# A change to a kernel

A Trainium2 kernel in raw Bass. Each change is traced through the code before it is run; then its result is given, and at the end why.

## The inputs

From the reference program:

~~~python
D_MODEL = 1024
BATCH = 1
SEQ = 256
DEPTH = 2
MEM_LEN = 256
HEAD_DIM = 64
LRU_WIDTH = 256
LRU_BLOCKS = 4
LRU_BLOCK = LRU_WIDTH // LRU_BLOCKS
CONV_WIDTH = 4
LRU_C = 8.0
FOX_HEADS = 8
FOX_WIDTH = FOX_HEADS * HEAD_DIM
RET_HEADS = 4
RET_WIDTH = RET_HEADS * HEAD_DIM
MIX_WIDTH = LRU_WIDTH + FOX_WIDTH + RET_WIDTH
SPLIT_SIZES = (LRU_WIDTH, LRU_WIDTH, FOX_WIDTH, FOX_WIDTH, FOX_WIDTH, FOX_HEADS, RET_WIDTH, RET_WIDTH, RET_WIDTH, RET_WIDTH)
IN_WIDTH = sum(SPLIT_SIZES)
CROSS_HEADS = 4
CROSS_HEAD_DIM = D_MODEL // CROSS_HEADS
D_FF = ((8 * D_MODEL + 3 * 256 - 1) // (3 * 256)) * 256
Q_BLOCK = 128
RET_CHUNK = 128
ROPE_THETA = 10000.0
EPS = 1e-6
DEPTH_2 = 1
D_MIX = D_MODEL
N_HEADS = 8
N_KV_HEADS = 2
D_ATTN = N_HEADS * HEAD_DIM
D_KV = N_KV_HEADS * HEAD_DIM
WINDOW = 128
BLOCK = 128
D_GMLP = D_MIX - D_ATTN
CHUNK = 128
N_GMLP_GROUPS = 8
GMLP_GROUP_DIM = D_GMLP // N_GMLP_GROUPS
D_IN = D_ATTN + 2 * D_KV + 2 * D_GMLP
N_EXPERTS = 16
CAPACITY_FACTOR = 2
def setup_inputs(seed=0):
    out = dict(first_inputs(seed))
    for name, value in second_inputs(seed + 1).items():
        if name != "x":
            out[name + "_2"] = value
    return out
def setup_inputs(seed=0):
    import zlib
    import numpy as np
    out = dict(_drawn_inputs(seed))
    spreads = {}
    factors = {'b_rg': 8.0,
     'b_ig': 8.0,
     'post_ffn_g': 3.208,
     'b_ada_2': 6.329,
     'norm_pre_mix_2': 3.564,
     'norm_post_mix_2': 4.075,
     'sink_2': 64.0,
     'sgu_ln_g_2': 21.609,
     'sgu_ln_b_2': 200.0,
     'b_s_2': 5.673,
     'norm_out_attn_2': 5.071,
     'norm_out_gmlp_2': 5.338,
     'norm_post_ffn_2': 4.462}
    for name, (base, spread) in spreads.items():
        noise = np.random.default_rng([zlib.crc32(name.encode()), seed]).standard_normal(out[name].shape)
        drawn = base * np.exp(spread * noise) if base else spread * noise
        out[name] = __import__('jax').numpy.asarray(drawn.astype(out[name].dtype))
    for name, factor in factors.items():
        out[name] = (out[name] * factor).astype(out[name].dtype)
    return out
~~~

## The kernel

This version passes the check below. Parts that the changes do not touch are left out, as marked.

~~~python
from contextlib import ExitStack
import math
import numpy as np
import concourse.bass as bass
from concourse import mybir
F32 = mybir.dt.float32
I32 = mybir.dt.int32
F32R = mybir.dt.float32r
ALU = mybir.AluOpType
ACT = mybir.ActivationFunctionType
AX = mybir.AxisListType
EPS = 1e-6
# ... lines 13 to 22 left out
for _n, _k in (("mem", 8), ("npm2", 8), ("noa2", 4), ("nog2", 4), ("npf2", 8), ("b_ada", 48), ("b_s", 8),
# ... lines 24 to 46 left out
NW = 4
# ... lines 48 to 67 left out
    def at(self, *name):
        family, n = self.value.get(name, (name[0], 1)) if self.first else self.value[name]
        return self.sem(family), n
# ... lines 71 to 75 left out
class Banks:
# ... lines 77 to 79 left out
    def begin(self):
        self.next, self.held, self.n = 0, {}, [0] * 4
    def take(self, name, hold):
        i = self.next % 4
        while i in self.held.values():
            i = (i + 1) % 4
        self.next = i + 1
# ... lines 87 to 105 left out
FILL = {("mix", 0): (("k", 0), ("k", 1), ("k", 2), ("k", 3)), ("post_mix", 0): (("v", 0), ("v", 1), ("v", 2), ("v", 3)),
        ("post_cross", 0): (("k", 0), ("k", 1)), ("post_ffn", 0): (("k", 2), ("k", 3)),
        ("mix", 1): (("v", 0), ("v", 1), ("v", 2)), ("post_mix", 1): (("v", 3),), ("post_cross", 1): (), ("post_ffn", 1): ()}
class Beside:
    def __init__(self):
        self.lanes = [[], []]
    def add(self, *jobs, lane=0):
        self.lanes[lane].extend(jobs)
    def step(self, n=1):
        for _ in range(n):
            for jobs in self.lanes:
                if jobs:
                    try:
                        next(jobs[0])
                    except StopIteration:
                        jobs.pop(0)
    def finish(self, job):
        while any(job in jobs for jobs in self.lanes):
# ... lines 124 to 132 left out
def memory(nc, ctx):
    M = Memory()
    def sb(name, shape, dt=F32, at=ctx):
        return at.enter_context(nc.sbuf_tensor(name, shape, dt))
    M.PS = ctx.enter_context(nc.psum_tensor("PS", [128, 8, 512], F32))
    C1, N1 = sb("C1", [128, NCONST + 512 + 3584]), sb("N1", [128, 4096])
    M.CST, M.AD = C1[:, 0:NCONST], [C1[:, NCONST + 256 * i:NCONST + 256 + 256 * i] for i in range(2)]
    J1 = C1[:, NCONST + 512:NCONST + 512 + 3584]
    M.ID = M.CST[:, 0:128]
    M.XN, M.GA = (N1[:, 2048 * i:2048 * i + 2048].rearrange("p (a b) -> p a b", a=2) for i in range(2))
    M.PP = [J1[:, 512 * i:512 + 512 * i] for i in range(3)]
    M.PQ = [J1[:, 1536 + 512 * i:2048 + 512 * i] for i in range(2)]
    M.JK = J1[:, 2560:3584]
    M.DG, M.D2, M.D3 = (M.JK[:, 256 * i:256 * i + 256] for i in range(1, 4))
    M.TEMP = [M.D2, M.D3, M.JK[:, 0:256]]
    M.SQ = M.JK[:, 256:768]
    M.PT = sb("PT", [128, PC["n"]])
    M.X = sb("X", [128, 2, 1024])
    M.WR = sb("WR", [128, 8, 16])
    M.T = sb("T", [128, 288])
    M.CSN = sb("CSN", [128, 4, 32])
    M.WF = sb("WF", [128, 8, 8])
    M.ONE = sb("ONE", [128, 8], F32R)
    M.FH, M.FL = (sb(n, [128, 64], F32R)[:, 0:64].rearrange("p (a b) -> p a b", a=8) for n in ("FH", "FL"))
    with ExitStack() as first:
        M.S = sb("S", [128, 10240], F32, first)
        M.BD = sb("BD", [128, 4, 128], F32, first)
        M.MEM = [sb(n, [128, 8, 256], F32R, first) for n in ("MEMh", "MEMl")]
        M.HT = [sb(n, [128, 8, 256], F32R, first) for n in ("HTh", "HTl")]
        M.W = sb("W", [128, 2048 * NW], F32, first)
        M.WH = [sb(f"WH{i}", [128, 2048], F32R, first) for i in range(2)]
        M.WL = [sb(f"WL{i}", [128, 2048], F32R, first) for i in range(2)]
        M.MX = [sb(n, [128, 8, 256], F32R, first) for n in ("MXh", "MXl")]
    M.XS = sb("XS", [128, 8, 512])
    M.XP = [sb(f"XP{i}", [128, 2, 1024], F32R) for i in range(2)]
    M.SEL = sb("SEL", [128, 2, 512], F32R)
    sb("under", [128, 1024])
    WB = sb("WB", [128, BIG * 5])
    M.SLG = sb("SLG", [128, 2, 512])
    M.HF = N1[:, 0:2048].rearrange("p (a b) -> p a b", a=8)
    M.YA = N1[:, 0:2048].rearrange("p (a b) -> p a b", a=2)
    M.W1 = N1[:, 2048:3072].rearrange("p (a b) -> p a b", a=4)
    M.PLACE = [(10240 + BIG * i, 10240 + BIG * i + BIG) for i in range(5)]
    M.PLACE.insert(1, None)
    M.BIG = [WB[:, BIG * i:BIG * i + BIG] for i in range(5)]
# ... lines 178 to 183 left out
    M.GB = view(9216, 1024)
    M.XN1, M.XE = view(7168, 2, 1024), view(2048, 2, 1024)
    M.QT, M.KT, M.V = view(0, 4, 256), view(1024, 4, 256), view(2048, 2, 512)
    M.XC, M.LY = view(3072, 2, 256), view(3584, 2, 256)
    M.A1, M.A2, M.A3, M.A4 = (view(4096 + 512 * i, 2, 256) for i in range(4))
    M.LX = view(5120, 2, 259)
    M.RQ, M.RK, M.RV, M.RG = (view(6144 + 512 * i, 2, 256) for i in range(4))
    M.QR, M.KR, M.S1 = view(8192, 2, 256), view(8704, 2, 256), view(9216, 2, 256)
    M.R1, M.R2 = (v.rearrange("p (t h f) -> p t h f", t=2, h=4) for v in (M.DG, M.D2))
    M.ZF = [v[0:8, :] for v in (M.DG, M.D2, M.D3, M.JK[:, 0:256])]
    M.CN = M.MX[0][0:72, 6, :]
    M.ANG = M.S[:, 9216:9280].rearrange("p (t f) -> p t f", t=2)
    M.TURNS = M.S[:, 9280:9344].rearrange("p (t f) -> p t f", t=2)
    M.REST = M.S[:, 9344:9472].rearrange("p (s t f) -> p s t f", s=2, t=2)
    M.CQ, M.TMP = view(0, 8, 256), view(0, 2, 1024)
    M.CV, M.CK = M.XN, N1[:, 2048:4096].rearrange("p (a b) -> p a b", a=8)
    M.A = [view(512 * i, 2, 256) for i in range(2)]
    M.AW = [view(3072 + 2048 * i, 8, 256) for i in range(2)]
    M.K2, M.V2 = view(1024, 2, 256), view(1536, 2, 128)
    M.VG, M.UG = view(1792, 2, 512), view(2816, 2, 512)
    M.G1, M.G2 = view(3840, 2, 512), view(4864, 2, 512)
    M.WS, M.LN = view(5888, 8, 128), view(6912, 2, 512)
    M.AT, M.GM = view(7936, 2, 512), view(8960, 2, 512)
    M.HD = [view(4096 + 704 * i, 704) for i in range(2)]
    M.HH = [view(5504 + 704 * i, 22, 32) for i in range(2)]
    M.SG = [view(6912 + 256 * i, 256) for i in range(2)]
    M.R4 = two(M.D3)
    M.DN = [view(8192 + 1024 * i, 2, 512) for i in range(2)]
    M.small, at = {}, 0
# ... lines 213 to 217 left out
        M.small[name] = M.T[:, at:at + n]
        at += n
    return M
def tensor_program(e, C):
    up, at, same, M = C.sig.up, C.sig.at, C.sig.same, C.M
    PS, HT, MX, MEM, X, S = M.PS, M.HT, M.MX, M.MEM, M.X, M.S
# ... lines 224 to 241 left out
    def unit(name, l, kind, n, off=0):
        m = C.units.add(name, l, kind, n, off)
        i = m % 2
        e.wait_ge(*at("low", m))
        a = 8 if kind == "cols" else 2
        return m, [x[i][:, :].rearrange("p (a b) -> p a b", a=a) for x in (M.WH, M.WL)]
    def proj_t(name, l, n, src, to, off=0, norm=None):
        m, u = unit(name, l, "cols", n, off)
        ps = two(take(to, hold=True))
        for j in range(2):
            for k in range(8):
                if norm and j == 0 and k % 2 == 0:
                    e.wait_ge(*at("biased_low", k + 1) if norm == ("mix2",) else free("turn", norm, k))
                ins = mm3(ps[:, j, :], part(u, slice(None), k, slice(128 * j, 128 * j + 128)), part(src, slice(None), k),
# ... lines 256 to 261 left out
    def proj_r(name, l, n, src, to, off=0):
        m, u = unit(name, l, "cols", n, off)
        ps = two(take(to, hold=True))
        for j in range(2):
            for k in range(8):
                ins = mm3(ps[:, j, :], part(src, slice(None), k, slice(128 * j, 128 * j + 128)), part(u, slice(None), k),
# ... lines 268 to 273 left out
    def y_unit(name, l, n, src, y, of=None, start=False, last=False):
        m, u = unit(name, l, "rows", n)
        for t in range(2):
            for h in range(2):
                for k in range(2):
                    if start and k == 0 and of:
                        e.wait_ge(*at("yfree", *of, t, h))
                    ins = mm3(PS[:, 2 * t + h, :], part(src, slice(None), k, slice(128 * t, 128 * t + 128)),
                              part(u, slice(None), k, slice(512 * h, 512 * h + 512)), start and k == 0, last and k == 1)
                if last and not (t and h):
                    ins.then_inc(*up("yfull", *y, t, h))
            if t:
                ins.then_inc(*up("unit", m))
            beside.step()
        if last:
            same(("yfull", *y, 1, 1), ("unit", m))
            same(("y", *y), ("unit", m))
        return m
    def out_unit(name, l, n, y, **kw):
        return y_unit(name, l, n, part(MX, slice(None), slice(2 * n, 2 * n + 2)), y, **kw)
    def turning(name, srcs, chunks):
        for k0 in range(0, chunks, 2):
            ps = two(take(("turn", name, k0)))
            for k in range(2):
                for t in range(2):
                    o, i = ps[:, k, 128 * t:128 * t + 128], srcs[t][:, 128 * (k0 + k):128 * (k0 + k) + 128]
# ... lines 300 to 307 stand in the diff
    def pre_norm(name, eighths=False):
        for t in range(2):
            e.wait_ge(*at("scaled_first", name, t))
            for k0 in range(0, 8, 2):
                use = ("turn", name, k0)
                if eighths or k0 == 4:
                    e.wait_ge(*at("scaled_second", name, t))
                if t == 0:
                    take(use, hold=True)
                ps = two(PS[:, 4 + C.banks.uses[use][0], :])
                for k in range(k0, k0 + 2):
                    i = M.XE[:, t, :].rearrange("p (q k) -> p k q", k=8)[:, k, :] if eighths else M.XN1[:, t, 128 * k:128 * k + 128]
                    ins = e.transpose(ps[:, k - k0, 128 * t:128 * t + 128], i, M.ID)
                if t:
                    ins.then_inc(*up("full", *use))
                    drop(use)
    def fill(l, kind, n):
        if kind == "k":
            proj_t("w_ck", l, n, MEM, ("k", l, n))
        else:
            proj_r("w_cv", l, n, MEM, ("v", l, n))
    def norm_after(place, name, layer):
# ... lines 330 to 335 left out
        nrm = norming(name)
        next(nrm)
        for u in units[:-1]:
            fill(layer, *u)
        beside.add(nrm)
        fill(layer, *units[-1])
        beside.finish(nrm)
# ... lines 343 to 356 left out
    def mixer(l):
        def forget():
# ... lines 359 to 361 left out
            for k in range(8):
                ins = mm3(ps[0:8, 0:256], (M.FH[:, k, :], M.FL[:, k, :]), part(HT, slice(None), k), k == 0, k == 7)
# ... lines 364 to 366 left out
            yield
            yield
        def parameters():
            for _ in range(8):
                yield
        def recurrence():
            for _ in range(4):
                yield
            e.wait_ge(*at("bd", l))
            e.wait_ge(*at("conv", l))
            for g in range(2):
                ps = two(take(("gate", l, g)))
                for c in range(2):
                    ins = mm(ps[:, c, :], M.BD[:, 2 * g + c, :], M.XC[:, c, :], True, True)
                ins.then_inc(*up("full", "gate", l, g))
                yield
            for _ in range(6):
                yield
        proj_t("w_in", l, 0, HT, ("lx", l), norm=("mix", l))
# ... lines 386 to 392 stand in the diff
        proj_t("w_in", l, 4, HT, ("kk", l, 0))
        proj_r("w_in", l, 6, HT, ("vv", l, 0))
        beside.finish(fg)
        def scores(h):
            c, po = h // 2, 64 * (h % 2)
            ps = PS[:, 0, :]
            if h:
                e.wait_ge(*at("sc_out", l, h - 1))
            elif l:
                e.wait_ge(*at("yfree", "ffn", l - 1, 0, 0))
            if h % 4 == 0:
                e.wait_ge(*free("q", l, h // 4))
                e.wait_ge(*free("kk", l, h // 4))
            if h == 0:
                e.wait_ge(*at("forget", l))
                e.wait_ge(*at("one_hot"))
            one = M.ONE[0:72, h:h + 1].broadcast_to([72, 128])
            for t in range(2):
                o, nk = ps[:, 0:128] if t == 0 else ps[:, 128:384], 128 * (t + 1)
# ... lines 412 to 414 left out
        def turned(h):
# ... lines 416 to 419 left out
            elif l:
                e.wait_ge(*at("yfree", "ffn", l - 1, 0, 1))
# ... lines 422 to 425 left out
        def values(h):
# ... lines 427 to 430 left out
            elif h % 2 == 0 and l:
                e.wait_ge(*at("yfree", "ffn", l - 1, 1, c))
# ... lines 433 to 469 left out
        proj_t("w_in", l, 3, HT, ("q", l, 1))
        heads(1)
        proj_t("w_in", l, 5, HT, ("kk", l, 1))
        heads(2)
        proj_r("w_in", l, 7, HT, ("vv", l, 1))
        heads(3)
        proj_r("w_in", l, 8, HT, ("rq", l), off=8)
        heads(4)
        proj_r("w_in", l, 9, HT, ("rk", l), off=8)
        heads(5)
        proj_r("w_in", l, 10, HT, ("rv", l), off=8)
        heads(6)
        proj_r("w_in", l, 11, HT, ("rg", l), off=8)
        heads(7)
        if l == 0:
            beside.finish(memory)
            e.wait_ge(*free("turn", ("mem",), 6))
        f0, f1, *late = FILL[("mix", l)]
# ... lines 488 to 490 left out
        for w, src in (("tq", M.RQ), ("tk", M.RK)):
            for _ in turning((w, l), [src[:, 0, :], src[:, 1, :]], 2):
# ... lines 493 to 497 left out
        y = ("mix", l)
# ... lines 499 to 522 left out
    def cross(l):
        def query(n):
            proj_t("w_cq", l, n, HT, ("cq", l, n), norm=("cross", l) if n == 0 else None)
# ... lines 526 to 556 left out
        y = ("cross", l)
        query(0)
        for i in range(6):
# ... lines 560 to 565 left out
            if i >= 4:
                e.wait_ge(*free("co", l, i - 4))
                out_unit("w_co", l, i - 4, y, of=("mix", l), start=i == 4)
# ... lines 569 to 571 left out
                C.units.order.append(("ada", 12 * l + i - 1))
        e.wait_ge(*free("co", l, 2))
        out_unit("w_co", l, 2, y)
        e.wait_ge(*free("co", l, 3))
        out_unit("w_co", l, 3, y, last=True)
    def ffn(l):
        y = ("ffn", l)
        def down(n):
            e.wait_ge(*at("hid", l, n))
            i = n % 4
            m = y_unit("w_down", l, n, part(MX, slice(None), slice(2 * i, 2 * i + 2)), y, of=("cross", l), start=n == 0, last=n == 10)
            same(("down", l, n), ("unit", m))
        for n in range(11):
            proj_t("w_gate", l, n, HT, ("g", l, n), norm=("ffn", l) if n == 0 else None)
            ada_sum(12 * l + n)
            proj_t("w_up", l, n, HT, ("u", l, n))
            if n > 1:
                down(n - 2)
            if n < 10:
                C.units.order.append(("ada", 12 * l + n + 2))
        down(9)
        ada_sum(12 * l + 11)
        down(10)
    pre_norm(("mix", 0))
    for l in range(2):
        mixer(l)
        norm_after(("post_mix", l), ("cross", l), l)
        cross(l)
        norm_after(("post_cross", l), ("ffn", l), 1)
        ffn(l)
        if l == 0:
            norm_after(("post_ffn", 0), ("mix", 1), 1)
    def second():
        pre_norm(("mix2",))
        for n in range(2):
            proj_t("w_in_2", 0, n, HT, ("q2", n), norm=("mix2",) if n == 0 else None)
        m, u = unit("w_in_2", 0, "cols", 2)
        ps = take(("kv2",))
        for k in range(8):
            mm3(ps[:, 0:256], part(u, slice(None), k, slice(0, 128)), part(HT, slice(None), k), k == 0, k == 7)
        for t in range(2):
            for k in range(8):
                ins = mm3(ps[:, 256 + 128 * t:384 + 128 * t], part(HT, slice(None), k, slice(128 * t, 128 * t + 128)),
                          part(u, slice(None), k, slice(128, 256)), k == 0, k == 7)
        ins.then_inc(*up("unit", m))
# ... lines 617 to 654 left out
        for j, (name, n) in enumerate((("v", 0), ("v", 1), ("u", 0), ("u", 1))):
            proj_r("w_in_2", 0, (5, 6, 3, 4)[j], HT, (name + "g", n))
# ... lines 657 to 668 left out
        for _ in turning(("gm",), [M.GM[:, 0, :], M.GM[:, 1, :]], 4):
# ... lines 670 to 673 left out
        out_unit("w_out_2", 0, 2, y, of=("ffn", 1), start=True)
        e.wait_ge(*at("scaled", ("at",), 0))
        for _ in turning(("at",), [M.AT[:, 0, :], M.AT[:, 1, :]], 4):
# ... lines 677 to 794 left out
def scalar_program(e, C):
    up, at, M, K = C.sig.up, C.sig.at, C.M, C.M.small
    PS, HT, MX, MEM, X = M.PS, M.HT, M.MX, M.MEM, M.X
# ... lines 798 to 802 left out
    def par(name, i=0, n=1):
        a = PC[name][0] + i
        return M.PT[:, a:a + n]
    def high(m):
        e.wait_ge(*at(f"w{m % NW}", m))
        if m >= 2:
            e.wait_ge(*at("unit", m - 2))
        e.activation(M.WH[m % 2][:, :], M.W[:, 2048 * (m % NW):2048 * (m % NW) + 2048], ACT.Copy).then_inc(*up("high", m))
        done.add(m)
    def ahead():
# ... lines 813 to 815 left out
    def early():
        m = here + 1
        if m < len(units) and m not in done:
            high(m)
    def unit(between=None, *args):
        nonlocal here
        ahead()
        here += 1
        if between:
            between(*args)
        beside.step(2)
    def full(*use):
        e.wait_ge(*at("full", *use))
        i, _ = C.banks.uses[use]
        return PS[:, 4 + i, :]
    def squares(name, src, ready):
        for t in range(2):
            for h in range(2):
                e.wait_ge(*at(*ready, t, h))
                e.activation(M.XN1[:, t, 512 * h:512 * h + 512], src[:, t, 512 * h:512 * h + 512], ACT.Square, scale=1.0 / 32,
                             accum_out=K["ss4"][:, 2 * t + h:2 * t + h + 1]).then_inc(*up("sq", name, t, h))
    def scaled(name, src=X, dst=M.XN1):
        for t in range(2):
            e.wait_ge(*at("rstd", name, t))
            e.activation(dst[:, t, 512:1024], src[:, t, 512:1024], ACT.Copy, scale=K["rs"][:, t:t + 1]).then_inc(
                *up("scaled_second", name, t))
    def turning(name, dst, first, chunks, gain):
        for k0 in range(0, chunks, 2):
            ps = two(full("turn", name, k0))
            for k in (k0, k0 + 1):
# ... lines 846 to 855 stand in the diff
            pass
    def post_squares(y, src=None):
        for t in range(2):
            for h in range(2):
                e.wait_ge(*at("yfull", *y, t, h))
                if t or h:
                    e.wait_ge(*at("ysq", *y, *((t, 0) if h else (0, 1))))
                i = PS[:, 2 * t + h, :] if src is None else src[:, t, 512 * h:512 * h + 512]
                e.activation(M.SQ, i, ACT.Square, scale=1.0 / 32, accum_out=K["ss4"][:, 2 * t + h:2 * t + h + 1]).then_inc(
                    *up("ysq", *y, t, h))
    def fill_out(l, kind, n):
        if kind == "k":
            e.activation(M.CK[:, 2 * n:2 * n + 2, :], two(full("k", l, n)), ACT.Copy).then_inc(*freed("k", l, n))
        else:
            e.activation(M.CV[:, :, 256 * n:256 * n + 256], two(full("v", l, n)), ACT.Copy).then_inc(*freed("v", l, n))
    def norm_after(place, nrm, layer):
        units = FILL[place]
        if len(units) < 2:
            early()
            next(nrm)
# ... lines 876 to 878 left out
            run_all(nrm)
            return
        unit()
        next(nrm)
# ... lines 883 to 886 left out
        beside.add(nrm)
        unit()
        fill_out(layer, *units[-1])
        beside.finish(nrm)
    def parameters():
        e.wait_ge(*at("par"))
        for l in range(2):
            e.activation(K["sp2"][:, 2 * l:2 * l + 2], par(f"lam{l}", 0, 2), ACT.Abs).then_inc(*step("act_step"))
# ... lines 895 to 901 left out
        e.activation(K["cs"], par("c", 0, 8), ACT.Tanh, scale=0.5).then_inc(*up("c_tanh"))
# ... lines 903 to 909 left out
    def mixer(l):
# ... lines 911 to 948 left out
            yield
            yield
            e.wait_ge(*at("a_sq", l))
            e.activation(flat(M.A3), flat(M.A3), ACT.Sqrt).then_inc(*up("a_root", l))
            yield
            yield
            yield
            yield
            e.wait_ge(*at("lru_out", l))
            e.activation(MX[0][:, 0:2, :], M.A2, ACT.Copy).then_inc(*up("lru_high", l))
        def q_out(n):
            e.activation(M.QT[:, 2 * n:2 * n + 2, :], two(full("q", l, n)), ACT.Copy, scale=0.125).then_inc(*freed("q", l, n))
        def k_out(n):
            e.activation(M.KT[:, 2 * n:2 * n + 2, :], two(full("kk", l, n)), ACT.Copy).then_inc(*freed("kk", l, n))
        def v_out(n):
            e.activation(M.V[:, :, 256 * n:256 * n + 256], two(full("vv", l, n)), ACT.Copy).then_inc(*freed("vv", l, n))
        unit()
        unit()
        e.activation(M.LY, two(full("ly", l)), ACT.Copy).then_inc(*freed("ly", l))
# ... lines 968 to 974 stand in the diff
        unit()
        k_out(0)
        unit()
        v_out(0)
        beside.finish(fg)
        def scores(h):
            P = M.PP[(12 * l + h) % 3]
            e.wait_ge(*at("nmx", l, h))
            for t in range(2):
                o, c = (P[:, 0:128], P[:, 128:384])[t], 2 * h + t
                ins = e.activation(o, o, ACT.Exp, bias=K["nmx"][:, c:c + 1], accum_out=K["sms"][:, c:c + 1])
            ins.then_inc(*up("exp", l, h))
        def turned(h):
            e.wait_ge(*at("pt", l, h))
            if h >= 2:
                e.wait_ge(*at("pv", l, h - 2))
            e.activation(M.PQ[h % 2][:, 0:384], PS[:, 1, 0:384], ACT.Copy).then_inc(*up("pt_out", l, h))
            if h == 7:
                C.sig.same(("yfree", "heads", l, 0, 1), ("pt_out", l, h))
# ... lines 994 to 1025 left out
        e.activation(M.S1, ps, ACT.Tanh, scale=0.5).then_inc(*up("rg_tanh", l))
        f0, f1, *late = FILL[("mix", l)]
        if l == 0:
            beside.finish(memory)
# ... lines 1030 to 1039 left out
        next(last)
# ... lines 1041 to 1047 left out
    def cross(l):
# ... lines 1049 to 1067 left out
        def values(h):
            ps = two(full("co", l, h))
            if h == 0:
                e.wait_ge(*at("y", "mix", l))
# ... lines 1072 to 1086 left out
    def ffn(l):
        for n in range(11):
            A, i = M.A[n % 2], n % 4
            unit()
            unit()
            g = two(full("g", l, n))
            if n >= 2:
                e.wait_ge(*at("hid", l, n - 2))
            e.activation(flat(A), flat(g), ACT.Tanh, scale=0.5).then_inc(*up("f_tanh", l, n))
            if n > 1:
                unit()
            e.wait_ge(*free("u", l, n))
            if n < 4:
                e.wait_ge(*at("y", "cross", l))
            else:
                e.wait_ge(*at("down", l, n - 4))
            e.activation(MX[0][:, 2 * i:2 * i + 2, :], A, ACT.Copy).then_inc(*up("f_hi", l, n))
        unit()
        unit()
    e.wait_ge(*at("set"))
    e.activation(K["warm"], K["zero"], ACT.Square).then_inc(*step("act_step"))
    squares(("mix", 0), X, ("x",))
# ... lines 1109 to 1117 stand in the diff
        norm_after(("post_mix", l), norming(("cross", l), par(f"pre_cross{l}", 0, 8), ("x", "mix", l)), l)
        cross(l)
        post_squares(("cross", l))
        norm_after(("post_cross", l), norming(("ffn", l), par(f"pre_ffn{l}", 0, 8), ("x", "cross", l)), 1)
        ffn(l)
        post_squares(("ffn", l))
        if l == 0:
            norm_after(("post_ffn", 0), norming(("mix", 1), par("pre_mix1", 0, 8), ("x", "ffn", 0)), 1)
    early()
    def second():
        nonlocal here
        squares(("mix2",), X, ("x", "ffn", 1))
        scaled(("mix2",))
        for k0 in range(0, 8, 2):
            for k in (k0, k0 + 1):
                e.wait_ge(*free("turn", ("mix2",), k0))
                e.activation(HT[0][:, k, :], M.TEMP[k % 3], ACT.Copy).then_inc(*up("hi", ("mix2",), k))
        for n in range(2):
            unit()
            e.activation(M.QT[:, 2 * n:2 * n + 2, :], two(full("q2", n)), ACT.Copy, scale=0.125).then_inc(*freed("q2", n))
        ahead()
# ... lines 1139 to 1163 left out
        for name, dst in (("v", M.VG), ("u", M.UG)):
            for n in range(2):
# ... lines 1166 to 1168 left out
                y = dst[:, :, 256 * n:256 * n + 256]
# ... lines 1170 to 1178 left out
        e.activation(M.XN[:, 0, 0:512], M.GM[:, 0, :], ACT.Square, accum_out=K["ss4"][:, 0:1]).then_inc(*up("gm_sq"))
        beside.finish(heads)
        run_all(turning(("gm",), MX, 4, 4, par("nog2", 0, 4)))
        e.wait_ge(*free("o2", 7))
        e.activation(M.XN[:, 0, 0:512], M.AT[:, 0, :], ACT.Square, accum_out=K["ss4"][:, 0:1]).then_inc(*up("at_sq"))
        unit()
        run_all(turning(("at",), MX, 0, 4, par("noa2", 0, 4)))
# ... lines 1186 to 1190 left out
    squares(("exp",), X, ("x", "mix2"))
    scaled(("exp",), X, M.XE)
# ... lines 1193 to 1225 left out
def vector_program(e, C):
    up, at, M, K = C.sig.up, C.sig.at, C.M, C.M.small
    PS, HT, MX, MEM, X = M.PS, M.HT, M.MX, M.MEM, M.X
# ... lines 1229 to 1233 left out
    def par(name, i=0, n=1):
        a = PC[name][0] + i
        return M.PT[:, a:a + n]
# ... lines 1237 to 1244 left out
    def low(m):
        i = m % 2
        e.wait_ge(*at("high", m))
        e.tensor_tensor(M.WL[i][:, :], M.W[:, 2048 * (m % NW):2048 * (m % NW) + 2048], M.WH[i][:, :].bitcast(F32),
                        ALU.subtract).then_inc(*up("low", m))
        done.add(m)
    def ahead():
        for m in range(here, min(here + 2, len(units))):
            if m not in done:
                low(m)
    def unit(between=None, *args):
        nonlocal here
        ahead()
        here += 1
        if between:
            between(*args)
        beside.step(2)
    def full(*use):
        e.wait_ge(*at("full", *use))
        i, _ = C.banks.uses[use]
        return PS[:, 4 + i, :]
    def mean_square(name, ready, t, out):
        e.wait_ge(*ready)
        stt(K["ms"][:, t:t + 1], K["ss4"][:, 2 * t:2 * t + 1], EPS, K["ss4"][:, 2 * t + 1:2 * t + 2], ALU.add, ALU.add).then_inc(
            *up(out, *name, t))
    def norm_head(name, src=X, dst=M.XN1):
        for t in range(2):
            mean_square((name,), at("sq", name, t, 1), t, "ms")
            e.wait_ge(*at("rstd", name, t))
            ts(dst[:, t, 0:512], src[:, t, 0:512], K["rs"][:, t:t + 1], None, ALU.mult).then_inc(*up("scaled_first", name, t))
    def turning(name, dst, first, chunks, gain):
        for k0 in range(0, chunks, 2):
            ps = two(full("turn", name, k0))
            e.wait_ge(*at("hi", name, k0 + 1))
            for k in (k0, k0 + 1):
                g = 1.0 if gain is None else gain[:, k:k + 1]
# ... lines 1281 to 1295 stand in the diff
                else:
                    e.wait_ge(*at("ysq", *y, t, 0))
                c = slice(512 * h, 512 * h + 512)
                i = PS[:, 2 * t + h, :] if src is None else src[:, t, c]
                g = gain[:, c]
                e.tensor_tensor(tmp[:, t, c], i, g, ALU.mult).then_inc(*up("yfree", *y, t, h))
            e.wait_ge(*at("prs", *y, t))
            for h in range(2):
                c = slice(512 * h, 512 * h + 512)
                e.wait_ge(*at("yfree", *y, t, h))
                stt(X[:, t, c], tmp[:, t, c], K["rs2"][:, t:t + 1], X[:, t, c], ALU.mult, ALU.add).then_inc(*up("x", *y, t, h))
    def modulation(i):
        acc, w = M.AD[i % 2], M.AW[i % 2]
        e.wait_ge(*at(f"aw{i % 2}", i))
        if i > 1:
            e.wait_ge(*at("ada_sum", ADA[i - 2]))
        if i == 0:
            e.wait_ge(*at("cs"))
        ts(acc, w[:, 0, :], K["cs"][:, 0:1], None, ALU.mult).then_inc(*step())
        for k in range(1, 8):
            if k % 2 == 0:
                yield
            own()
            stt(acc, w[:, k, :], K["cs"][:, k:k + 1], acc, ALU.mult, ALU.add).then_inc(*(up("ada_acc", ADA[i]) if k == 7 else step()))
        yield
    def ada_sum(i):
        n = ADA[i]
        e.wait_ge(*at("ada_sum", n))
        i, _ = C.banks.uses[("ada", n)]
# ... lines 1325 to 1330 left out
        if sec < 2:
            s = 8 * sec + 2 * j
            o, b, i = K["MT"][:, s:s + 2], par("b_ada", s, 2), ps[:, 0:2]
        else:
            o, b, i = (v[32 * j:32 * j + 32] for v in (K["MT"][:, 8 * sec - 8:8 * sec], par("b_ada", 8 * sec, 8), ps[:, 0:8]))
        stt(o, i, 1.0 if sec in (1, 4) else 0.0, b, ALU.add, ALU.add).then_inc(*freed("ada", n))
    def norm_after(place, nrm):
        units = FILL[place]
        if len(units) < 2:
            next(nrm)
            for _ in units:
                unit()
            run_all(nrm)
            return
        unit()
        next(nrm)
        for _ in units[1:-1]:
            unit()
        beside.add(nrm)
        unit()
        beside.finish(nrm)
    def parameters():
        e.wait_ge(*at("par"))
        for l in range(2):
            ts(K["sp1"][:, 2 * l:2 * l + 2], par(f"lam{l}", 0, 2), -1.0, 0.0, ALU.mult, ALU.max)
# ... lines 1356 to 1370 left out
        for l in range(2):
            ts(K["hb"][:, 4 * l:4 * l + 2], par(f"b_rg{l}", 0, 2), 0.5, None, ALU.mult)
            ins = ts(K["hb"][:, 4 * l + 2:4 * l + 4], par(f"b_ig{l}", 0, 2), 0.5, None, ALU.mult)
# ... lines 1374 to 1376 left out
        stt(K["cs"], K["cs"], 1.0, par("c", 0, 8), ALU.add, ALU.mult).then_inc(*step())
# ... lines 1378 to 1415 left out
    def mixer(l):
        ZF = M.ZF
        def forget():
# ... lines 1419 to 1423 left out
            else:
                e.wait_ge(*at("y", "ffn", 0))
# ... lines 1426 to 1447 left out
        def recurrence():
            e.wait_ge(*free("lx", l))
            for c in range(2):
                o = M.XC[:, c, :]
                w = [par(f"conv_w{l}", 2 * j + c) for j in range(4)]
                ts(o, M.LX[:, c, 3:259], w[3], par(f"conv_b{l}", c), ALU.mult, ALU.add).then_inc(*step())
# ... lines 1454 to 1480 left out
            own()
            stt(flat(M.A3), flat(M.A3), 1.0, flat(M.A2), ALU.add, ALU.mult).then_inc(*up("a_sq", l))
            yield
            e.wait_ge(*at("a_root", l))
            stt(flat(M.A4), flat(M.A4), 0.5, flat(M.A3), ALU.mult, ALU.mult).then_inc(*step())
            yield
            own()
            for c in range(2):
                e.tensor_tensor_scan(M.A2[:, c, :], M.A1[:, c, :], M.A4[:, c, :], 0.0, ALU.mult, ALU.add).then_inc(*step())
                yield
            own()
            stt(flat(M.A2), flat(M.A2), 0.5, flat(M.LY), ALU.mult, ALU.mult).then_inc(*up("lru_out", l))
            e.wait_ge(*at("lru_high", l))
            e.tensor_tensor(MX[1][:, 0:2, :], M.A2, MX[0][:, 0:2, :].bitcast(F32), ALU.subtract).then_inc(*up("lru", l))
        unit()
        ps = two(full("lx", l))
        e.memset(M.LX[:, :, 0:3], 0.0)
        e.tensor_copy(M.LX[:, :, 3:259], ps).then_inc(*freed("lx", l))
        unit()
# ... lines 1500 to 1506 stand in the diff
        beside.finish(fg)
        def maxima(h):
            P, col = M.PP[(12 * l + h) % 3], 2 * h
            ps = PS[:, 0, :]
            e.wait_ge(*at("scores", l, h))
            if h >= 3:
                e.wait_ge(*at("pt", l, h - 3))
            for t, (a, b, m) in enumerate(((0, 128, C_MASK + 128), (128, 384, C_MASK))):
                ins = e.tensor_tensor_reduce(P[:, a:b], ps[:, a:b], M.CST[:, m:m + b - a if t else m + 128], 1.0, NEG, ALU.add, ALU.max,
                                             K["mxx"][:, col + t:col + t + 1])
            ins.then_inc(*up("sc_out", l, h))
            if h == 7:
                same(("yfree", "heads", l, 0, 0), ("sc_out", l, h))
            e.wait_ge(*at("sc_out", l, h))
            ts(K["nmx"][:, col:col + 2], K["mxx"][:, col:col + 2], -1.0, None, ALU.mult).then_inc(*up("nmx", l, h))
        def probabilities(h):
            P, col = M.PP[(12 * l + h) % 3], 2 * h
            e.wait_ge(*at("exp", l, h))
            e.reciprocal(K["rcp"][:, col:col + 2], K["sms"][:, col:col + 2]).then_inc(*step())
# ... lines 1526 to 1555 left out
        def retained():
            i, _ = C.banks.uses[("ry", l)]
# ... lines 1558 to 1561 left out
            e.tensor_reduce(K["s80"], y8, AX.X, ALU.add).then_inc(*step())
# ... lines 1563 to 1567 left out
            e.tensor_reduce(K["s82"], groups(M.A4), AX.X, ALU.add).then_inc(*step())
# ... lines 1569 to 1576 left out
            for _ in range(6):
# ... lines 1578 to 1584 left out
        if l == 0:
            beside.finish(memory)
        heads(7)
        for w, dst in (("tq", M.QR), ("tk", M.KR)):
            ps = two(full("turn", (w, l), 0))
            for k in range(2):
                ins = ts(dst[:, k, :], ps[:, k, :], 1.0, 0.0, ALU.mult, ALU.add)
# ... lines 1592 to 1601 left out
        next(last)
        beside.add(last)
        unit()
        for _ in FILL[("mix", l)][2:]:
            unit()
        beside.finish(last)
        unit()
    def cross(l):
        def scores(h):
            P, col = M.PP[h % 3], 2 * h
            ps = two(full("cs", l, h))
            e.tensor_reduce(K["mxx"][:, col:col + 2], ps, AX.X, ALU.max).then_inc(*step())
            own()
            ts(K["nmx"][:, col:col + 2], K["mxx"][:, col:col + 2], -1.0, None, ALU.mult).then_inc(*up("cnmx", l, h))
            e.wait_ge(*free("cs", l, h))
            e.reciprocal(K["rcp"][:, col:col + 2], K["sms"][:, col:col + 2]).then_inc(*step())
            own()
            for t in range(2):
                o = P[:, 256 * t:256 * t + 256]
                ins = ts(o, o, K["rcp"][:, col + t:col + t + 1], None, ALU.mult)
            ins.then_inc(*up("cprobs", l, h))
        def values(h):
            ps = two(full("co", l, h))
            e.wait_ge(*at("co_high", l, h))
# ... lines 1626 to 1638 stand in the diff
                unit()
            if i >= 2:
                values(i - 2)
        unit()
        unit()
# ... lines 1644 to 1650 stand in the diff
            unit()
            next(job)
            g, u = flat(two(full("g", l, n))), flat(two(full("u", l, n)))
            e.wait_ge(*at("f_tanh", l, n))
            stt(flat(A), flat(A), 1.0, g, ALU.add, ALU.mult).then_inc(*freed("g", l, n))
            next(job)
            if n > 1:
                unit()
            next(job)
            e.wait_ge(*free("g", l, n))
            stt(flat(A), flat(A), 0.5, u, ALU.mult, ALU.mult).then_inc(*freed("u", l, n))
            e.wait_ge(*at("f_hi", l, n))
            e.tensor_tensor(MX[1][:, 2 * i:2 * i + 2, :], A, MX[0][:, 2 * i:2 * i + 2, :].bitcast(F32), ALU.subtract).then_inc(
                *up("hid", l, n))
# ... lines 1665 to 1691 stand in the diff
        nonlocal here
        e.wait_ge(*free("ada", 23))
        e.tensor_tensor(K["gs"][:, 0:8], par("npm2", 0, 8), K["MT"][:, 8:16], ALU.mult)
        e.tensor_tensor(K["gs"][:, 8:16], par("npf2", 0, 8), K["MT"][:, 24:32], ALU.mult).then_inc(*up("gs"))
        norm_head(("mix2",))
        e.wait_ge(*at("gs"))
        for k0 in range(0, 8, 2):
            ps = two(full("turn", ("mix2",), k0))
            for k in (k0, k0 + 1):
                if k >= 3:
                    e.wait_ge(*at("biased_low", k - 3))
                ins = ts(M.TEMP[k % 3], ps[:, k - k0, :], K["gs"][:, k:k + 1], K["MT"][:, k:k + 1], ALU.mult, ALU.add)
            ins.then_inc(*freed("turn", ("mix2",), k0))
            for k in (k0, k0 + 1):
                e.wait_ge(*at("hi", ("mix2",), k))
                e.tensor_tensor(HT[1][:, k, :], M.TEMP[k % 3], HT[0][:, k, :].bitcast(F32), ALU.subtract).then_inc(*up("biased_low", k))
        e.wait_ge(*at("gb", "mix2"))
        e.tensor_tensor(M.GA[:, 0, :], M.GA[:, 0, :], M.GB, ALU.mult).then_inc(*up("ga_mix"))
        unit()
        unit()
        ahead()
# ... lines 1713 to 1718 left out
        def scores(h):
# ... lines 1720 to 1725 left out
            e.tensor_reduce(K["mxx"][:, col:col + 2], two(P), AX.X, ALU.max).then_inc(*step())
# ... lines 1727 to 1746 left out
        for name, dst in (("v", M.VG), ("u", M.UG)):
            for n in range(2):
# ... lines 1749 to 1751 left out
                y = dst[:, :, 256 * n:256 * n + 256]
# ... lines 1753 to 1776 left out
        for t in range(2):
            ps = full("sgu", t)
            o = M.GM[:, t, :]
            e.tensor_tensor(o.rearrange("p (g c) -> p g c", g=8), ps.rearrange("p (g c) -> p g c", g=8),
                            par("b_s", 0, 8).unsqueeze(2).broadcast_to([128, 8, 64]), ALU.add).then_inc(*freed("sgu", t))
# ... lines 1782 to 1784 left out
        def half_head(name, src, square, rs):
            e.tensor_tensor_reduce(M.XN[:, 1, 0:512], src[:, 1, :], src[:, 1, :], 1.0, 0.0, ALU.mult, ALU.add,
# ... lines 1787 to 1791 left out
            for t in (1, 0):
                e.wait_ge(*at("rstd", name, t))
                ts(src[:, t, :], src[:, t, :], rs[:, t:t + 1], None, ALU.mult).then_inc(*up("scaled", name, t))
# ... lines 1795 to 1797 left out
        run_all(turning(("gm",), MX, 4, 4, par("nog2", 0, 4)))
# ... lines 1799 to 1801 left out
        run_all(turning(("at",), MX, 0, 4, par("noa2", 0, 4)))
# ... lines 1803 to 1806 left out
        post_norm(("mix2",), M.GA[:, 0, :])
    second()
    norm_head(("exp",), X, M.XE)
# ... lines 1810 to 1819 left out
    e.tensor_reduce(K["amx"], lg, AX.X, ALU.max).then_inc(*step())
# ... lines 1821 to 1831 left out
    for _ in range(4):
# ... lines 1833 to 1853 left out
    e.tensor_tensor(M.GA[:, 1, :], M.GA[:, 1, :], M.GB, ALU.mult).then_inc(*up("ga_moe"))
    for k in range(1, 8, 2):
        ts(M.XS[:, k, :], full("xs", k), K["gs"][:, 8 + k:9 + k], K["MT"][:, 16 + k:17 + k], ALU.mult, ALU.add).then_inc(*freed("xs", k))
    for ex in range(16):
# ... lines 1858 to 1869 left out
        for hf in range(2):
# ... lines 1871 to 1873 left out
            for t in range(2):
                o = M.YA[:, t, 512 * hf:512 * hf + 512]
                e.wait_ge(*at("full", "scat", ex, hf, t))
                if ex < 15:
                    i, _ = C.banks.uses[("scat", ex, hf, t)]
# ... lines 1879 to 1889 left out
    post_norm(("moe",), M.GA[:, 1, :], M.YA, M.YA)
def gpsimd_program(e, C):
    up, at, M, K, D = C.sig.up, C.sig.at, C.M, C.M.small, C.D
# ... lines 1893 to 1903 left out
    def gain(row, *to):
        e.dma_start(M.GB, row.broadcast_to([128, 1024])).then_inc(*up("gb", *to, by=16))
# ... lines 1906 to 1909 left out
    for l in range(2):
        rstd(("mix", l))
        e.wait_ge(*free("turn", ("mix", l), 6))
# ... lines 1913 to 1919 left out
        if l == 0:
            e.dma_start(M.WR[:, :, :], D["w_router_2"][0].rearrange("(p k) n -> p k n", k=8)).then_inc(*up("wr", by=16))
            rstd(("mem",))
# ... lines 1923 to 1939 left out
        gain(D["post_mix_g"][l:l + 1, :], "mix", l)
        post_rstd(("mix", l))
        rstd(("cross", l))
        e.wait_ge(*at("x", "mix", l, 1, 1))
        gain(D["post_cross_g"][l:l + 1, :], "cross", l)
        post_rstd(("cross", l))
        rstd(("ffn", l))
        e.wait_ge(*at("x", "cross", l, 1, 1))
        gain(D["post_ffn_g"][l:l + 1, :], "ffn", l)
        if l:
            e.wait_ge(*at("y", "cross", 1))
# ... lines 1951 to 1953 left out
        post_rstd(("ffn", l))
    e.wait_ge(*at("x", "ffn", 1, 1, 1))
    gain(D["norm_post_mix_2"][0:1, :], "mix2")
# ... lines 1957 to 1975 left out
    gain(D["norm_post_ffn_2"][0:1, :], "moe")
# ... lines 1977 to 1985 left out
def sync_program(e, C, out):
    up, at, same, M, K, D = C.sig.up, C.sig.at, C.sig.same, C.M, C.M.small, C.D
    units = C.units.all
    def load_unit(m):
        name, l, kind, n, off = units[m]
        w, a = D[name][l], 8
        src = w[:, 256 * n + off:256 * n + off + 256] if kind == "cols" else w[256 * n:256 * n + 256, :]
        if kind == "rows":
            a = 2
        if m >= NW:
            e.wait_ge(*at("low", m - NW))
        e.dma_start(M.W[:, 2048 * (m % NW):2048 * (m % NW) + 2048].rearrange("p (a b) -> p a b", a=a),
                    src.rearrange("(k p) n -> p k n", p=128)).then_inc(*up(f"w{m % NW}", m, by=16))
    def load_modulation(i):
        e.wait_ge(*(at("ada_acc", ADA[i - 2]) if i % 12 > 1 else at("y", "mix", i // 12)))
        n = ADA[i]
        e.dma_start(M.AW[i % 2], D["w_ada_2"][0][:, 256 * n:256 * n + 256].rearrange("(k p) n -> p k n", p=128)).then_inc(
            *up(f"aw{i % 2}", i, by=16))
    for t in range(2):
        e.dma_start(M.X[:, t, :], D["x"][0, 128 * t:128 * t + 128, :]).then_inc(*up(f"x{t}", by=16))
# ... lines 2006 to 2017 stand in the diff
        for h in range(2):
            same(("mem", t, h), (f"mem{t}",))
    for what, i in C.units.order[NW - 1:]:
        if what == "unit":
            load_unit(i)
        else:
            load_modulation(i)
    n = len(units)
    nbuf = len(M.BIG)
    c = 0
    def buffer():
        nonlocal c
        i = c % nbuf
        if c >= nbuf:
            e.wait_ge(*at("chunk", c - nbuf))
        elif M.PLACE[i] is None:
            e.wait_ge(*C.free("o2", 7))
        else:
            lo, hi = M.PLACE[i]
            e.wait_ge(*at("full", "v", 1, 3))
            e.wait_ge(*at("full", "ug", 1))
            for m in range(n - NW, n):
                if 18944 + 2048 * (m % NW) < hi and 18944 + 2048 * (m % NW + 1) > lo:
                    e.wait_ge(*at("low", m))
# ... lines 2042 to 2051 left out
    for t in range(2):
        for h in range(2):
            e.wait_ge(*at("x", "moe", t, h))
        e.dma_start(out[0, 128 * t:128 * t + 128, :], M.X[:, t, :]).then_inc(*up("out", t, by=16))
    e.wait_ge(*at("out", 1))
class Shared:
    def __init__(self, M, D, sig):
        self.M, self.D, self.sig = M, D, sig
# ... lines 2060 to 2064 left out
    def freed(self, *use):
        i, _ = self.banks.uses[use]
        return self.sig.sem(f"bank{i}"), 1
def program(nc, D, out):
    with ExitStack() as ctx:
        C = Shared(memory(nc, ctx), D, Signals(nc, ctx))
# ... lines 2071 to 2079 left out
        def _(e):
            tensor_program(e, C)
        @block.scalar
        def _(e):
            scalar_program(e, C)
        @block.vector
        def _(e):
            vector_program(e, C)
        @block.gpsimd
        def _(e):
            gpsimd_program(e, C)
        @block.sync
        def _(e):
            sync_program(e, C, out)
_DIRECT = ["x", "mem", "post_mix_g", "w_in", "w_rg", "w_ig", "w_out", "post_cross_g", "w_cq",
# ... lines 2095 to 2097 left out
def layout(inputs):
    g = {k: np.ascontiguousarray(inputs[k]) for k in _DIRECT}
    def rows(a):
# ... lines 2101 to 2104 left out
    for l in range(2):
        parts += [rows(inputs[n][l]) for n in ("pre_mix_g", "pre_cross_g", "pre_ffn_g", "conv_w", "conv_b", "b_rg", "b_ig",
                                               "lru_lambda")]
    parts += [rows(inputs["mem_norm_g"]), rows(inputs["norm_pre_mix_2"]), rows(inputs["norm_out_attn_2"]),
              rows(inputs["norm_out_gmlp_2"]), eighths(inputs["norm_pre_ffn_2"])]
    for s in range(6):
        parts.append((eighths if s in (3, 4) else rows)(np.asarray(inputs["b_ada_2"])[0, 1024 * s:1024 * s + 1024]))
    parts += [
              rows(inputs["b_s_2"]), rows(inputs["c_2"])]
# ... lines 2114 to 2131 left out
~~~

## The check

Each version is built for the chip and then run in the instruction-level simulator with its race detector on. The run must end, and the outputs must be finite and agree with the reference within bounds. A version can fail by a data race, a semaphore race, a deadlock, NaN or inf, wrong values, a read of memory that it has not written, or a refusal by the build. The simulator fills memory that was never written with NaN and refuses most reads of bytes that still belong to an earlier tile.

## Change 1, to the kernel above

~~~diff
--- before.py
+++ after.py
@@ -300,8 +300,9 @@
                     ins = e.transpose(o, i, M.ID)
             ins.then_inc(*up("full", "turn", name, k0))
             yield
-    def norming(name, rows=M.XN1):
-        yield
+    def norming(name, rows=M.XN1, pad=0):
+        for _ in range(1 + pad):
+            yield
         e.wait_ge(*at("scaled_first", name, 1))
         e.wait_ge(*at("scaled_second", name, 1))
         yield from turning(name, [rows[:, 0, :], rows[:, 1, :]], 8)
@@ -386,7 +387,7 @@
         proj_t("w_in", l, 1, HT, ("ly", l))
         fg, rec = forget(), recurrence()
         beside.add(fg, rec)
-        memory = norming(("mem",), M.XN)
+        memory = norming(("mem",), M.XN, 2)
         if l == 0:
             beside.add(parameters(), memory, lane=1)
         proj_t("w_in", l, 2, HT, ("q", l, 0))
@@ -846,10 +847,12 @@
                 g = 1.0 if gain is None else gain[:, k:k + 1]
                 e.activation(dst[0][:, first + k, :], ps[:, k - k0, :], ACT.Identity, scale=g).then_inc(*up("hi", name, k))
             yield
-    def norming(name, gain, ready, src=X, dst=HT, rows=M.XN1):
+    def norming(name, gain, ready, src=X, dst=HT, rows=M.XN1, pad=0):
         squares(name, src, ready)
         yield
         scaled(name, src, rows)
+        for _ in range(pad):
+            yield
         yield from turning(name, dst, 0, 8, gain)
     def run_all(job):
         for _ in job:
@@ -968,7 +971,7 @@
         fg, rec = forget(), recurrence()
         beside.add(fg, rec)
         if l == 0:
-            memory = norming(("mem",), par("mem", 0, 8), ("mem",), M.XN, MEM, M.XN)
+            memory = norming(("mem",), par("mem", 0, 8), ("mem",), M.XN, MEM, M.XN, 2)
             beside.add(parameters(), memory, lane=1)
         unit()
         q_out(0)
@@ -1109,9 +1112,9 @@
     scaled(("mix", 0))
     high(0)
     here = 0
-    early()
     e.wait_ge(*at("par"))
     run_all(turning(("mix", 0), HT, 0, 8, par("pre_mix0", 0, 8)))
+    early()
     for l in range(2):
         mixer(l)
         post_squares(("mix", l))
@@ -1281,15 +1284,18 @@
                 ins = stt(dst[1][:, first + k, :], ps[:, k - k0, :], g, dst[0][:, first + k, :].bitcast(F32), ALU.mult, ALU.subtract)
             ins.then_inc(*freed("turn", name, k0))
             yield
-    def norming(name, gain, dst=HT, *rows):
+    def norming(name, gain, dst=HT, *rows, pad=0):
         norm_head(name, *rows)
-        yield
+        for _ in range(1 + pad):
+            yield
         yield from turning(name, dst, 0, 8, gain)
     def run_all(job):
         for _ in job:
             pass
-    def post_norm(y, gain, src=None, tmp=M.TMP):
+    def post_norm(y, gain, src=None, tmp=M.TMP, between=None):
         for t in range(2):
+            if t and between:
+                between()
             for h in range(2):
                 if h:
                     mean_square(y, at("ysq", *y, t, 1), t, "pms")
@@ -1500,7 +1506,7 @@
         fg, rec = forget(), recurrence()
         beside.add(fg, rec)
         if l == 0:
-            memory = norming(("mem",), par("mem", 0, 8), MEM, M.XN, M.XN)
+            memory = norming(("mem",), par("mem", 0, 8), MEM, M.XN, M.XN, pad=2)
             beside.add(parameters(), memory, lane=1)
         for _ in range(3):
             unit()
@@ -1626,13 +1632,13 @@
             e.tensor_tensor(MX[1][:, 2 * h:2 * h + 2, :], ps, MX[0][:, 2 * h:2 * h + 2, :].bitcast(F32), ALU.subtract).then_inc(
                 *freed("co", l, h))
         unit()
-        job = modulation(12 * l)
+        jobs = [modulation(12 * l + i) for i in range(2)]
         for i in range(6):
             if i < 4:
                 scores(i)
-            else:
-                next(job)
-                next(job)
+            if i >= 2:
+                for _ in range(2):
+                    next(jobs[i // 2 - 1])
             if i + 1 < 4:
                 unit()
             if i >= 4:
@@ -1644,7 +1650,7 @@
     def ffn(l):
         for n in range(11):
             A, i = M.A[n % 2], n % 4
-            job = modulation(12 * l + n + 1)
+            job = modulation(12 * l + n + 1) if n else iter(range(4))
             unit()
             next(job)
             ada_sum(12 * l + n)
@@ -1665,27 +1671,27 @@
         unit()
         ada_sum(12 * l + 11)
         unit()
+    nrm = norming(("mix", 0), par("pre_mix0", 0, 8))
+    next(nrm)
+    low(0)
     e.wait_ge(*at("id"))
     for i in range(2):
         ins = e.tensor_copy(M.ONE[64 * i:64 * i + 64, :], M.ID[0:64, 0:8])
     ins.then_inc(*up("one_hot"))
-    nrm = norming(("mix", 0), par("pre_mix0", 0, 8))
-    next(nrm)
-    low(0)
     e.wait_ge(*at("par"))
     run_all(nrm)
     for l in range(2):
         mixer(l)
         e.wait_ge(*at("gb", "mix", l))
-        post_norm(("mix", l), M.GB)
+        post_norm(("mix", l), M.GB, between=None if l else ahead)
         norm_after(("post_mix", l), norming(("cross", l), par(f"pre_cross{l}", 0, 8)))
         cross(l)
         e.wait_ge(*at("gb", "cross", l))
-        post_norm(("cross", l), M.GB)
+        post_norm(("cross", l), M.GB, between=None if l else ahead)
         norm_after(("post_cross", l), norming(("ffn", l), par(f"pre_ffn{l}", 0, 8)))
         ffn(l)
         e.wait_ge(*at("gb", "ffn", l))
-        post_norm(("ffn", l), M.GB)
+        post_norm(("ffn", l), M.GB, between=None if l else ahead)
         if l == 0:
             norm_after(("post_ffn", 0), norming(("mix", 1), par("pre_mix1", 0, 8)))
     def second():
@@ -2006,12 +2012,14 @@
         for h in range(2):
             same(("x", t, h), (f"x{t}",))
     e.dma_start(M.CST[:, 0:128], D["consts"][:, 0:128]).then_inc(*up("id", by=16))
+    load_unit(0)
     e.dma_start(M.PT[:, :], D["params"]).then_inc(*up("par", by=16))
-    for m in range(NW - 1):
-        load_unit(m)
     e.dma_start(K["posf"].bitcast(I32), D["positions_t"]).then_inc(*up("sm", 0, by=16))
     e.dma_start(K["bf"][0:8, :], D["fox_b_t"]).then_inc(*up("sm", 1, by=16))
     e.dma_start(K["snk"], D["sink_2"].broadcast_to([128, 8])).then_inc(*up("sm", by=16))
+    e.wait_ge(*at("w0", 0))
+    for m in range(1, NW - 1):
+        load_unit(m)
     e.dma_start(M.CST[:, 128:NCONST], D["consts"][:, 128:NCONST]).then_inc(*up("cst", by=16))
     for t in range(2):
         e.dma_start(M.XN[:, t, :], D["mem"][0, 128 * t:128 * t + 128, :]).then_inc(*up(f"mem{t}", by=16))
~~~

### Trace

1. Hunks in order.
 - Tensor `norming` gains `pad`; the memory job uses pad 2 (banks 4 to 7, `M.XN`).
 - Scalar `norming` gets the same pad, after `scaled`; the memory job passes 2.
 - Scalar `early()` (that is, `high(1)`, W slot 1, WH[1]) moves behind the first `turning`.
 - Vector `norming` gets `pad`; `post_norm` gets `between`, called at t = 1; the memory job uses pad 2.
 - Vector `cross` runs modulations 12l and 12l+1 (AW[0], AW[1], AD[0], AD[1]); `ffn` n = 0 takes a dummy iterator.
 - Vector start: `next(nrm)` and `low(0)` move ahead of the `id` wait and the writes of `M.ONE`; layer 0 `post_norm` calls pass `ahead`.
 - Sync: `load_unit(0)` precedes the PT load; units 1 and 2 follow the small loads and a wait on `w0`.

2. Pads. Do the three engines stay in phase? Tensor: nexts 1 to 3 yield, next 4 turns k0 = 0. Scalar: next 1 `squares`, next 2 `scaled` then a yield, next 3 yields, next 4 turns. Vector: next 1 `norm_head`, nexts 2 and 3 yield, next 4 turns. All shift by 2. `pad=2` is passed by keyword behind `*rows` on Vector, so it is not taken for a row. Other callers have pad 0 and keep one yield.

3. Does memory still end before `beside.finish(memory)`? Tensor finishes it after `heads(7)`, Vector before, so a leftover would matter. The parameter job spends 8 yields and one stop, so steps 1 to 9; memory's nexts start at step 10 and its turnings fall on steps 13 to 16. Ten units at two steps each (q0, kk0, vv0, q1, kk1, vv1, rq, rk, rv, rg) give 20. Step 16 falls in rk. The question closes if each projection steps twice, as Scalar's and Vector's `beside.step(2)` and Tensor's `y_unit` do; Tensor's projection tails are left out. The gate and turn bank interleaving rests partly on left-out recurrence lines, but the turns move the same way on each engine.

4. Modulation. `i // 2 - 1` for i = 2, 3, 4, 5 is 0, 0, 1, 1, two nexts each. A generator does k = 0,1 / 2,3 / 4,5 / 6,7 in four nexts, so both end in `cross`. `ffn` calls `next(job)` four times per n, and `iter(range(4))` supplies four for n = 0. n = 1 runs modulation 12l+2, n = 10 runs 12l+11; none is lost.

5. Could the earlier modulation(1) hang or race? Its load waits `at("y", "mix", i // 12)`, already met. Tensor's `("ada", 12 * l + i - 1)` can name 0 and 1 only at i = 1 and 2, among the queries; the unit loads in front wait `low(m - NW)`, lows of units already consumed. For l = 1, modulation 13 waits `ada_sum` of ADA[11], issued by Tensor before `down(10)` of layer 0. AD[1] is protected by that wait. `load_modulation(2)` still waits `ada_acc` of ADA[0]. Closed.

6. `between=ahead`. After the last unit of a phase the lows are done through `here`, so the call adds `low(here + 1)`, which waits `high(here + 1)`. Does Scalar reach it? `post_squares` waits only `yfull` and its own `ysq`; then `norm_after` begins with `unit()`, since layer 0 fills hold 4, 2 and 2 units. That `high` waits for unit here-1, the finished last output unit, and for a load waiting on `low(here - 3)`. Scalar's `ahead` body is left out; Vector's printed form covers two units. WL[(here+1) % 2] is safe because `high(m)` follows `unit(m - 2)`. No cycle.

7. Scalar `early()` later: Vector's first `unit()` needs `high(1)`. Scalar reaches it after turnings whose banks Tensor fills from `scaled_first` and `scaled_second`. `high(1)` waits `w1`, which Sync issues after `w0`. Sync waits only for its own DMA there. The three preloads keep indices 0, 1, 2, so `order[NW - 1:]` still matches. `high(0)` waits `w0`, and `low(0)` waits `high(0)`; `scaled` before it waits on `rstd`, fed by Vector's `norm_head`, which precedes `low(0)`. No cycle.

8. The Vector start hunk reorders `e.wait_ge(*at("id"))`. Who reads `M.ID`? Vector's copy to `M.ONE`, still behind the wait, and Tensor's transposes, the first of them `e.transpose(ps[:, k - k0, 128 * t:128 * t + 128], i, M.ID)` in `pre_norm(("mix", 0))`. ID is written by the DMA `M.CST[:, 0:128]` with `id` += 16. What orders the transpose behind it?

9. `pre_norm` prints `e.wait_ge(*at("scaled_first", name, t))` and `scaled_second`, and the main body goes from the definition of `ffn` straight to `pre_norm(("mix", 0))`. Neither holds an `id` wait. Before the change, Vector waited `id` first and only then ran `norm_head`, so `scaled_first` carried the order to Tensor. Now `norm_head` waits `sq` and `rstd`, and `scaled_first` is raised before the `id` wait.

10. Does another path carry it? `sq` comes from Scalar after `set` and the x loads. `ms` and `rstd` pass between Vector and the gpsimd engine. The x loads use semaphores `x0` and `x1`, different from `id`. Their earlier issue on the same queue gives nothing: the Trainium skill (DMA: Bandwidth & Descriptors) says completion is not FIFO per issuing engine and that the completion semaphore is the ordering available. Nothing printed on the path to the first transpose waits for `w0`, `par` or the later loads either. Tensor's `one_hot` wait stands in `scores`, far behind the first transposes.

11. Tensor's helper lines at its head, and the first gpsimd lines, are left out; an `id` wait there would restore the order. The printed lines show none: Scalar's `set` wait and Vector's `id` wait stand beside their start-up calls, while Tensor has nothing beside `pre_norm`. `M.ONE` itself stays covered by `one_hot`.

12. Weighing: pads, modulation, `ahead` and the loads close or show no break. The riskiest access is the first transpose reading `M.ID`, whose only printed ordering came through Vector's wait before `norm_head`. With that moved, the `id` DMA write and the Tensor read have nothing printed between them. The forecast is a data race on the identity at the first transpose, with passing possible if a left-out Tensor line waits on `id`.

Verdict before the run: it fails with a data race (chance of passing: 45 in 100).

### Result

The version failed with a data race.

~~~text
RaceCondition: Single-core race (core 0)
READ(C1) without proper synchronization with prior op WRITE(C1) that updates s_id to 16, but this READ only waited on s_id >= 0. The prior op is SDMA packets on HWDGE queue of SP (qSPDynamicHW) engines 0,1,2,3,4,5,6,7,8,9,10,11,12,13,14,15 (#2 on engine 0).
Prior Instruction I-14867 :  SP DMACopy out=[dt.float32@C1_set:[[6720, 128], [1, 128]]] in=[dt.float32@in_consts_set:[[2624, 128], [1, 128]]] queue=qSPDynamicHW mode=Copy oob_is_err=True cce_op=AluOpType.bypass single_packet=False ant_dge_precooked=True  update:S[s_id]+=16
Current Instruction I-53 :  PE Matmult wait:S[s_scaled_first]>=1 out=[dt.float32@PS_set+2048:[[4096, 128], [1, 128]]] in=[dt.float32@C1_set:[[6720, 128], [1, 128]], dt.float32@S_set+7168:[[10240, 128], [1, 128]]] start_tensor_calc=True stop_tensor_calc=True is_transpose=True tile_size=(128, 128) tile_position=(0, 0) 
~~~

## Trying a fix

Steps 8 to 10 found it: I-53 is that transpose, reading `M.XN1` (`S_set+7168`) and `M.ID` in `C1`; it waits only `s_scaled_first>=1`, while I-14867 raises `s_id` to 16. Tensor needs its own `id` wait before `pre_norm`, covering later transposes too; Vector's new order stays.

~~~diff
--- before.py
+++ after.py
@@ -594,4 +594,5 @@
         ada_sum(12 * l + 11)
         down(10)
+    e.wait_ge(*at("id"))
     pre_norm(("mix", 0))
     for l in range(2):
~~~

The wait orders the full completion of the identity load before every later transpose on Tensor. Sync issues that load before any of its waits that depend on another engine, so no cycle arises, and no count changes. The remaining risk is a fault that this early stop hid: the earlier lows through `between=ahead`, the modulation in `cross`, or a left-out reader that relied on Vector's old order. The printed lines show none, so passing is likely. Chance of passing: 87 in 100.

The patched version passed the check.

The run confirms that the race on the identity is gone and that the rest of change 1 passes beside the repair; the patched version was not run on a chip. The patch cures the fault: the first transpose reads `M.ID`, so its engine needs this order. It gives up nothing of change 1, and Vector keeps its early start. Pads, modulations and `between=ahead` passed together, so none of them is proven alone.

## Why change 1 failed

The rule comes from the Trainium skill (DMA: Bandwidth & Descriptors): only the full completion count shows that a DMA's data has landed. Before the change Vector waited for it ahead of `norm_head`, and Tensor inherited that order through `scaled_first`. By that page a chip has the same missing order: a late identity would give wrong transposes (not run).

The trace in hindsight. The forecast was right. Steps 8 to 10 decided it and hold, with the exact pair the message names.

Steps 3, 6 and 11 leaned on left-out lines. The result settles step 11's doubt: no `id` wait preceded the first transpose. The pass of the patched version supports the closures of steps 2 to 7 in the simulator only.

To carry over. When a change moves a wait on one engine behind the increment that another engine waits for, list every buffer the other engine reads or writes and check whether that wait was its only order behind an earlier access to it, by a DMA or by an engine.
